# Transformer layer with attention, gated mixing and a top-4 mixture of experts

A Trainium2 kernel in Tile, and a series of changes to it. Each change is traced through the code, then its result is given.

The layer builds two mixing branches and their projections with fp32 operands split into high and low F32R parts, then normalizes, routes each of 512 tokens to four of 32 experts, and builds the index table `gidx` and the weight table `wslot`. `moe` unrolls the experts. SP streams weight units into nine landing buffers, ACT and DVE split them into ten rotating tiles, and PE multiplies them with the transposed rows of each expert. The first 128 rows of an expert always run; further passes of 128 or 64 rows run inside `tc.If` blocks on a three-bit level per expert, with rows gathered by Pool into `xg[0]` and `xg[1]` and activations parked in `actd`. Outputs of the experts before the last are added into `ysum` by indirect DMA, and the last expert leads into the final normalization. Tile derives the semaphores from the tiles each instruction touches, while `queue` and `after` pin the issue order of the splits and the pending work.

## The inputs

The reference program's inputs, by name, type and shape:

~~~text
x: float32 [1, 512, 1024]
c: float32 [1, 1024]
w_ada: float32 [1, 1024, 6144]
b_ada: float32 [1, 6144]
w_in: float32 [1, 1024, 7680]
gm_ln_g: float32 [1, 512]
gm_ln_b: float32 [1, 512]
gm_w_s: float32 [1, 8, 128, 128]
gm_b_s: float32 [1, 8, 128]
w_branch_a: float32 [1, 512, 1024]
w_branch_b: float32 [1, 512, 1024]
w_out: float32 [1, 1024, 1024]
rel_bias: float32 [32, 24]
ln1_g: float32 [1, 1024]
ln1_b: float32 [1, 1024]
w_router: float32 [1, 1024, 32]
b_router: float32 [1, 32]
w_gate: float32 [1, 32, 1024, 1024]
b_gate: float32 [1, 32, 1024]
w_up: float32 [1, 32, 1024, 1024]
b_up: float32 [1, 32, 1024]
w_down: float32 [1, 32, 1024, 1024]
b_down: float32 [1, 32, 1024]
ln2_g: float32 [1, 1024]
ln2_b: float32 [1, 1024]
~~~

## The kernel

This version passes the check below. Parts that the changes do not touch are left out, as marked.

~~~python
from collections import namedtuple
from contextlib import ExitStack, contextmanager
from functools import partial
import numpy as np
import concourse.bass as bass
import concourse.tile as tile
from concourse import mybir
F32 = mybir.dt.float32
F32R = mybir.dt.float32r
BF = mybir.dt.bfloat16
I32 = mybir.dt.int32
U32 = mybir.dt.uint32
AF = mybir.ActivationFunctionType
ALU = mybir.AluOpType
AX = mybir.AxisListType.X
ET = mybir.EngineType
PSUM = bass.MemoryType.PSUM
DRAM = bass.MemoryType.DRAM
P = 128
H = P // 2
T = 512
D = 1024
KT = D // P
NE = 32
TOPK = 4
ALPHA = 2.0 ** 0.25
EPS = 1e-5
NEG = -1e30
LIMIT = 7.0
SEGS = (383, 255, 255)
SEG0 = (0, 383, 638)
OOB = 70000.0
NLAND = 9
# ... lines 34 to 40 left out
    def bucket(d):
        return d if d < 16 else 15 + int((edges <= d).sum())
# ... lines 43 to 58 left out
def layer(tc, I, out, dump=None, n_exp=NE):
    nc = tc.nc
    V, S, G, PE, SP = nc.vector, nc.scalar, nc.gpsimd, nc.tensor, nc.sync
    main = ExitStack()
    dram = main.enter_context(tc.tile_pool(name="dram", bufs=1, space=DRAM))
    cp = main.enter_context(tc.tile_pool(name="cp", bufs=1))
    land = main.enter_context(tc.tile_pool(name="land", bufs=4))
    splA = main.enter_context(tc.tile_pool(name="splA", bufs=4))
    o0d = dram.tile([T, 528], F32, name="o0d")
    rowd = dram.tile([4, D], F32, name="rowd")
    h2d = dram.tile([T, D], F32, name="h2d")
    ysum = dram.tile([T, D], F32, name="ysum")
    actd = [dram.tile([P, D], F32, name=f"actd{j}") for j in range(3)]
    toep = [dram.tile([8, P, n], F32, name=f"toep{g}") for g, n in enumerate(SEGS)]
    cst = cp.tile([P, 2 * P], F32, name="cst_s")
# ... lines 74 to 76 left out
    ones = cp.tile([P, P], F32, name="ones")
    G.memset(ones, 1.0)
    epsT = cp.tile([P, 1], F32, name="epsT")
    G.memset(epsT, EPS)
    inorder = cp.tile([P, 4], I32, name="inorder")
    G.iota(inorder, pattern=[[P, 4]], base=0, channel_multiplier=1)
    balld = dram.tile([96, 2 * D], BF, name="balld")
    selb = cp.tile([96, NE], BF, name="selb")
    gidx = cp.tile([P, P], I32, name="gidx")
    wslot = cp.tile([P, P], F32, name="wslot")
    levw = cp.tile([1, 8], I32, name="levw")
    xrow = cp.tile([P, D], F32, name="xrow")
    G.memset(xrow, 0.0)
    ysv = ysum.rearrange("(r p) f -> p r f", p=P)
    def split_half(src, w, eng=V):
        hi = S.copy(w[:, 0], src)
        return hi, eng.tensor_tensor(w[:, 1], src, w[:, 0].bitcast(F32), op=ALU.subtract)
    def wload(ap, pool=None, eng=SP):
        t = (pool or land).tile([P, 2048], F32, name="land")
        eng.dma_start(t.rearrange("p (k f) -> p k f", k=ap.shape[1]), ap)
        return t
    def wsplit(t, alloc, eng=V):
        res = []
        for h in range(2):
            w = alloc(h)
            split_half(t[:, D * h:D * h + D], w, eng)
            res.append(w)
        return res
    def halfA(h):
        return splA.tile([P, 2, D], F32R, name="splA")
    def rstd_of(dst, var, bias=epsT, scale=1.0):
        root = S.activation(dst, var, AF.Sqrt, bias=bias, scale=scale)
        V.reciprocal(dst, dst)
        return root
    @contextmanager
    def after(*ins):
        with ExitStack() as es:
            for i in ins:
                es.enter_context(tc.issue_after(i.ins))
            yield
    def ln_stats(small, src, tag, *eps):
        n = src.shape[-1] // 512
        st = small.tile([P, n, 6], F32, name=tag + "st", bufs=2)
        for i in range(n):
            V.bn_stats(st[:, i], src[:, 512 * i:512 * i + 512])
        mv = small.tile([P, 2], F32, name=tag + "mv", bufs=2)
        V.bn_aggr(mv, st)
        rs = small.tile([P, 1], F32, name=tag + "rs", bufs=2)
        root = rstd_of(rs, mv[:, 1:2], *eps)
        return mv, rs, root
    def normalize(small, dst, src, mv, rs):
        nb = small.tile([P, 1], F32, name="nb", bufs=2)
        V.scalar_tensor_tensor(nb, mv[:, 0:1], -1.0, rs, op0=ALU.mult, op1=ALU.mult)
        S.activation(dst, src, AF.Identity, scale=rs, bias=nb)
    def hilo(dst_hi, dst_lo, src):
        return S.copy(dst_hi, src), V.tensor_tensor(dst_lo, src, dst_hi.bitcast(F32), op=ALU.subtract)
    def mm3(o, l, r, start, stop):
        PE.matmul(o, l[0], r[0], start=start, stop=False)
        PE.matmul(o, l[0], r[1], start=False, stop=False)
        return PE.matmul(o, l[1], r[0], start=False, stop=stop)
    front = ExitStack()
    big = front.enter_context(tc.tile_pool(name="big", bufs=4))
    fa = ExitStack()
    f = fa.enter_context(tc.tile_pool(name="f", bufs=1, side="right"))
    pA = fa.enter_context(tc.tile_pool(name="pA", bufs=1, space=PSUM))
    def b16(dt, *shape):
        return big.tile([P, *shape], dt, name="b16")
    def t2(shape=(512,)):
        return f.tile([P, *shape], F32, name="t2", bufs=22)
    def q4(dt=F32, shape=(D,), parts=P):
        return f.tile([parts, *shape], dt, name="q4", bufs=3)
    def mmt():
        return pA.tile([P, 512], F32, name="mm", bufs=4)
    def att():
        return pA.tile([P, 512], F32, name="at", bufs=2)
    def ptt():
        return pA.tile([P, 4, P], F32, name="pt", bufs=1)
    def pot():
        return pA.tile([P, 512], F32, name="po", bufs=1)
    cs = f.tile([P, KT], F32, name="cs")
    SP.dma_start(cs, I["c"].rearrange("o (p k) -> (o p) k", p=P))
    ce = f.tile([P, KT], F32, name="ce")
# ... lines 159 to 166 left out
    bada = f.tile([48, P], F32, name="bada")
# ... lines 168 to 181 left out
    st = f.tile([P, 4, 2, 6], F32, name="xst")
    mv = f.tile([P, 4, 2], F32, name="xmv")
    rs = f.tile([P, 4], F32, name="xrs")
# ... lines 185 to 191 left out
    bcol = f.tile([P, 48], F32, name="bcol")
# ... lines 193 to 195 left out
    modc = f.tile([P, 2, KT], F32, name="modc")
# ... lines 197 to 200 left out
    for hc in range(2):
# ... lines 202 to 219 left out
        for kt in range(4 * hc, 4 * hc + 4):
            pt = ptt() if kt % 2 else pA.tile([P, 4, P], F32, name="po", bufs=1)
# ... lines 222 to 227 left out
    def chunk(view, c0, nk=2):
        res = []
        for a in range(nk):
            res += wsplit(wload(view[:, 4 * a:4 * a + 4, c0:c0 + 512]), halfA)
        return res
    def projT(c0, evac):
        ps = [mmt() for _ in range(4)]
        for hu, w in enumerate(chunk(wiv, c0)):
            for cb in range(4):
                for k in range(2):
                    kt = 2 * hu + k
                    s = slice(k * 512 + cb * P, k * 512 + cb * P + P)
                    mm3(ps[cb], (w[:, 0, s], w[:, 1, s]), (hh[:, kt], hl[:, kt]), kt == 0, kt == KT - 1)
                if hu == 3:
                    evac(cb, ps[cb])
# ... lines 243 to 254 left out
    def ev_gelu(dst):
        def ev(b, ps):
            dst[b] = t2()
            S.activation(dst[b], ps, AF.Gelu_apprx_tanh)
        return ev
# ... lines 260 to 267 left out
    bsr = f.tile([8, P], F32, name="bada")
    SP.dma_start(bsr, I["gm_b_s"])
    bsT = f.tile([P, 8], F32, name="bsT")
# ... lines 271 to 276 left out
    for h in range(2):
        pt = ptt()
        for i in range(4):
            PE.transpose(pt[:, i], wsr[:, 4 * h + i], ident)
        S.copy(wsT[:, 4 * h:4 * h + 4], pt)
    projN(512, 1, ev_gelu(vt), early)
    vst = f.tile([P, 4, 6], F32, name="vst")
    vmv = f.tile([P, 4, 2], F32, name="vmv")
    vrs = f.tile([P, 4], F32, name="vrs")
# ... lines 286 to 296 left out
    for g in range(8):
        ps = pot()
        PE.matmul(ps[:, :256].rearrange("p (n c) -> p n c", n=4), wsT[:, g], vn[:, :, 64 * g:64 * g + 64],
                  start=True, stop=True)
        for n in range(4):
            V.scalar_tensor_tensor(ya[n][:, 64 * g:64 * g + 64], ps[:, 64 * n:64 * n + 64], bsT[:, g:g + 1],
# ... lines 303 to 305 left out
    relb = f.tile([33, 24], F32, name="relb")
# ... lines 307 to 309 left out
    for g in range(3):
        n = SEGS[g]
        ps = att()
        PE.matmul(ps[:8, :n], relb[:, 8 * g:8 * g + 8], ohb[:, SEG0[g]:SEG0[g] + n], start=True, stop=True)
        fv = f.tile([8, 512], F32, name="t2", bufs=22)
        S.copy(fv[:, :n], ps[:8, :n])
        G.dma_start(toep[g], fv[:, None, :n].to_broadcast([8, P, n]))
    def bias_tile(g, h0, nh, w):
        t = f.tile([P, nh, w], F32, name="bias", bufs=2)
        n = SEGS[g]
        SP.dma_start(t, bass.AP(tensor=toep[g].tensor, offset=toep[g].offset + h0 * P * n + 127,
                                ap=[[n - 1, P], [2 * P * n, nh], [1, w]]))
        return t
    yaT = b16(F32R, 2, 4, T)
    for db in range(4):
        pt = ptt()
        for n in range(4):
            PE.transpose(pt[:, n], ya[n][:, db * P:db * P + P], ident)
        src = pt.rearrange("p n (i r) -> p n i r", r=4)
        dh = yaT[:, 0, db].rearrange("p (r n i) -> p n i r", r=4, n=4)
        dl = yaT[:, 1, db].rearrange("p (r n i) -> p n i r", r=4, n=4)
# ... lines 331 to 333 left out
    def mod_row(m, i):
# ... lines 335 to 337 left out
        for h in range(2):
            ps = att()
            PE.matmul(ps[0:1], ones[:, 0:1], acc[:, 512 * h:512 * h + 512], start=True, stop=True)
            V.tensor_tensor(br[:, 512 * h:512 * h + 512], ps[0:1], br[:, 512 * h:512 * h + 512], op=ALU.add)
        if m == 4:
            V.tensor_scalar(br, br, 1.0, None, op0=ALU.add)
        G.dma_start(rowd[i:i + 1], br)
    stats = [f.tile([P, 4, 2, 8], F32, name=f"stats{g}") for g in range(3)]
    og = [[None] * 4 for _ in range(3)]
    def attention(g, between=()):
# ... lines 348 to 350 left out
        def ev_copy(dst, eng, perm):
# ... lines 352 to 361 left out
            return ev
        projN(base + 1024, 1 if g == 0 else 4, ev_copy(vv, S, False))
        if between:
            mod_row(*between.pop())
# ... lines 366 to 373 left out
        for j in range(8 // nh):
# ... lines 375 to 377 left out
            for b in range(4):
# ... lines 379 to 384 left out
                for i in range(nh):
                    h = h0 + 2 * i
                    r = slice(64 * (h % 2), 64 * (h % 2) + 64)
                    PE.matmul(sv[:, i], q[h // 2][r, b * P:b * P + P], k[h // 2][r, kc:kc + wv], start=True, stop=True)
                sc = f.tile([P, 512], F32, name="sc", bufs=2)
                scv = sc[:, :nh * wv].rearrange("p (h w) -> p h w", h=nh)
# ... lines 391 to 393 left out
                nm = f.tile([P, 4], F32, name="nm", bufs=3)
# ... lines 395 to 398 left out
                nt = nh * nkb
                pt = ptt()
                for i in range(nt):
                    PE.transpose(pt[:, i], sc[:, i * P:i * P + P], ident)
                pT = f.tile([P, 4, P], F32, name="pT", bufs=2)
                V.tensor_copy(pT[:, :nt], pt[:, :nt])
                po = pot()
                for i in range(nh):
# ... lines 407 to 419 left out
    for i, nm in enumerate(("b_gate", "b_up")):
        bA = q4(F32, (D,), 96)
        bB = f.tile([96, D], BF, name="t2", bufs=22)
# ... lines 423 to 431 left out
    sels = f.tile([96, NE], F32, name="sels")
# ... lines 433 to 448 left out
    def ev_brA(db, ps):
        S.copy(brA[:, db], ps)
    branch("w_branch_a", yaT, ev_brA)
    gt = [None] * 16
    def gates(c):
        def ev(cb, ps):
            t = t2()
            gt[4 * c + cb] = t
            S.copy(t.rearrange("p (r i) -> p i r", r=4), ps.rearrange("p (i r) -> p i r", r=4))
        projT(5632 + 512 * c, ev)
# ... lines 459 to 462 left out
    st0 = f.tile([P, 4, 16], F32, name="st0")
# ... lines 464 to 470 left out
    cg = f.tile([P, 3, 4, 8], F32, name="cg")
    mm_ = f.tile([P, 2, 4, 8], F32, name="mm_")
# ... lines 473 to 477 left out
    dd = f.tile([P, 3, 4, 8], F32, name="dd")
# ... lines 479 to 486 left out
    for r in range(4):
# ... lines 488 to 491 left out
        G.tensor_tensor(og[0][r], og[0][r], og[2][r], op=ALU.add)
        pt = ptt()
        for db in range(4):
            PE.transpose(pt[:, db], og[0][r][:, db * P:db * P + P], ident)
        hilo(ybT[:, 0, :, r * P:r * P + P], ybT[:, 1, :, r * P:r * P + P], pt)
    if dump:
        dump("y_b", og[0])
    gone = f.tile([P, 1], F32, name="gone")
# ... lines 500 to 509 left out
    def ev_brB(db, ps):
        t = gt[8 + db]
        V.tensor_tensor(t, ps, t, op=ALU.mult)
        (G if db < 5 else V).tensor_tensor(t, t, brA[:, db], op=ALU.add)
        hilo(mh[:, db], ml[:, db], t)
# ... lines 515 to 517 left out
    f = fb.enter_context(tc.tile_pool(name="f2", bufs=1, side="right", reuse_waits="tile"))
    pB = fb.enter_context(tc.tile_pool(name="pB", bufs=1, space=PSUM, reuse_waits="tile"))
    def r4(name, bufs=2):
        return f.tile([P, D], F32, name=name, bufs=bufs)
    wov = I["w_out"].rearrange("(kt p) f -> p kt f", p=P)
    wo = []
    for a in range(4):
# ... lines 525 to 527 left out
        else:
            w2 = big.tile([P, 2, 2, D], F32R, name="b16")
# ... lines 530 to 532 left out
    def row(nm, src):
        rows[nm] = r4("row_" + nm, 1)
        SP.dma_start(rows[nm], src[0].partition_broadcast(P))
# ... lines 536 to 545 left out
    col2 = f.tile([P, 2, KT], F32, name="col2")
    for i in range(2):
        SP.dma_start(col2[:, i], rowd[1 + i].rearrange("(k p) -> p k", p=P))
    wr = f.tile([P, KT, NE], F32, name="wr")
    SP.dma_start(wr, I["w_router"].rearrange("(kt p) e -> p kt e", p=P))
    brt = f.tile([1, NE], F32, name="brt")
    SP.dma_start(brt, I["b_router"])
    pl = pB.tile([P, NE], F32, name="pl", bufs=1)
    for kt in range(KT):
        PE.matmul(pl[0:1], col2[:, 1, kt:kt + 1], wr[:, kt], start=kt == 0, stop=kt == KT - 1)
    V.tensor_tensor(brt, pl[0:1], brt, op=ALU.add)
    V.tensor_tensor(wr, wr, col2[:, 0, :, None].to_broadcast([P, KT, NE]), op=ALU.mult)
    trib = f.tile([P, P], BF, name="trib")
    tri = f.tile([P, P], F32, name="pj", bufs=2)
    SP.dma_start(tri, I["cst"][:, 2 * P:3 * P])
    pow8 = f.tile([P, NE], F32, name="pow8")
# ... lines 562 to 564 left out
    oneb = f.tile([P, P], BF, name="oneb")
    V.memset(oneb, 1.0)
    val = f.tile([P, 4], F32, name="val")
    G.iota(val, pattern=[[P, 4]], base=1, channel_multiplier=1,
           allow_small_or_imprecise_dtypes=True)
    eps = {}
    for tag, sc in (("l1", ALPHA ** -2), ("l2", ALPHA ** 2)):
        eps[tag] = f.tile([P, 1], F32, name=tag + "eps")
# ... lines 573 to 575 left out
    pcnt = pB.tile([P, NE], F32, name="pcnt", bufs=1)
    ptab = pB.tile([P, P], F32, name="ptab", bufs=1)
    ptabw = pB.tile([P, 2 * P], F32, name="ptabw", bufs=1)
    ends = f.tile([P, 3], F32, name="ends")
# ... lines 580 to 582 left out
    def y_add(y, rows):
        G.indirect_dma_start(out=ysum, out_offset=bass.IndirectOffsetOnAxis(ap=rows, axis=0),
                             in_=y, in_offset=None, bounds_check=T - 1, oob_is_err=False, compute_op=ALU.add)
    def y_init(r, y, o):
        for n in range(2):
            s = slice(512 * n, 512 * n + 512)
            PE.matmul(o[n], bdn[:96, 1, P * r:P * r + P], bdn[:96, 0, s], start=True, stop=True)
            V.tensor_tensor(y[:, s], o[n], g2[:, s], op=ALU.mult)
        y_add(y, inorder[:, r:r + 1])
    def mix(r):
        t = ts[r]
        m = hs[r] = r4("h2", 4)
        ps = [pB.tile([P, 512], F32, name="mx", bufs=2) for _ in range(2)]
        def part(n, kts):
            s = slice(512 * n, 512 * n + 512)
            for kt in kts:
                mm3(ps[n], (mh[:, kt, r * P:r * P + P], ml[:, kt, r * P:r * P + P]),
                    (wo[kt][:, 0, s], wo[kt][:, 1, s]), kt == 0, kt == KT - 1)
        if r == 0:
            for kt in range(0, KT, 2):
                for n in range(2):
                    part(n, (kt, kt + 1))
        for n in range(2):
            if r:
                part(n, range(KT))
            s = slice(512 * n, 512 * n + 512)
            V.tensor_tensor(m[:, s], ps[n], rows["g1"][:, s], op=ALU.mult)
            V.scalar_tensor_tensor(t[:, s], t[:, s], ALPHA, m[:, s], op0=ALU.mult, op1=ALU.add)
    def row_stats(r, tag):
        if r > 1:
            mv, rs, root = ln_stats(f, ts[r], tag, eps[tag], sc[tag])
            nm = f.tile([P, 1], F32, name=tag + "nm", bufs=2)
            V.tensor_scalar(nm, mv[:, 0:1], -1.0, None, op0=ALU.mult)
            return nm, rs, root
        sm = f.tile([P, 4], F32, name=tag + "sm", bufs=2)
# ... lines 618 to 621 left out
        rs = f.tile([P, 1], F32, name=tag + "rs", bufs=2)
        V.reciprocal(rs, sm[:, 3:4])
        return sm[:, 1:2], rs, root
    def norms(r):
        t = ts[r]
        nm, rs, _ = row_stats(r, "l1")
        V.scalar_tensor_tensor(t, t, nm, rows["ln1_g"], op0=ALU.add, op1=ALU.mult)
        V.scalar_tensor_tensor(t, t, rs, rows["ln1_b"], op0=ALU.mult, op1=ALU.add)
        SP.dma_start(ysv[:, r], t)
        nm, rs, root = row_stats(r, "l2")
        h = hs[r]
        norm = V.tensor_scalar(h, t, nm, rs, op0=ALU.add, op1=ALU.mult)
        return norm, root
    def route(r):
        h = hs[r]
        hT = f.tile([P, KT, P], F32, name="h2T", bufs=1)
        for a in range(2):
            pt = pB.tile([P, 4, P], F32, name="pt2", bufs=2)
            for i in range(4):
                kt = 4 * a + i
                PE.transpose(pt[:, i], h[:, kt * P:kt * P + P], ident)
            (V.tensor_copy if a and r > 1 else S.copy)(hT[:, 4 * a:4 * a + 4], pt)
        G.tensor_tensor(h, h, rows["sc2"], op=ALU.mult)
        G.tensor_tensor(h, h, rows["sh2"], op=ALU.add)
        SP.dma_start(h2v[:, r], h)
        pl = pB.tile([P, NE], F32, name="pl", bufs=1)
        for kt in range(KT):
            PE.matmul(pl, hT[:, kt], wr[:, kt], start=kt == 0, stop=False)
        PE.matmul(pl, ones[0:1, :], brt, start=False, stop=True)
        lg = f.tile([P, NE], F32, name="lg", bufs=2)
        V.tensor_copy(lg, pl)
        if dump:
            dump(f"lg{r}", lg)
        v8 = f.tile([P, 8], F32, name="v8", bufs=2)
        i8 = f.tile([P, 8], U32, name="i8", bufs=1)
        V.max(v8, lg)
        V.max_index(i8, v8, lg)
        ef = f.tile([P, TOPK], F32, name="ef", bufs=2)
        V.tensor_copy(ef, i8[:, :TOPK])
        oh = f.tile([P, TOPK, NE], F32, name="oh", bufs=2)
        V.tensor_tensor(oh, iota_e[:, None, :].to_broadcast([P, TOPK, NE]), ef[:, :, None].to_broadcast([P, TOPK, NE]),
                        op=ALU.is_equal)
        ohb_ = f.tile([P, NE], BF, name="ohbf", bufs=4)
        with nc.allow_low_precision("zeros and ones"):
            V.tensor_reduce(ohb_, oh.rearrange("p k e -> p e k"), op=ALU.add, axis=AX)
        ohs.append(ohb_)
        pp = pB.tile([P, NE], F32, name="pl", bufs=1)
        for i in range(r):
            PE.matmul(pp, oneb, ohs[i], start=i == 0, stop=False)
        PE.matmul(pp, trib, ohb_, start=r == 0, stop=True)
        PE.matmul(pcnt, oneb, ohb_, start=r == 0, stop=r == 3)
        pos = f.tile([P, TOPK], F32, name="pos", bufs=2)
        pj = f.tile([P, TOPK, NE], F32, name="pj", bufs=2)
        V.tensor_tensor(pj, oh, pp[:, None, :].to_broadcast([P, TOPK, NE]), op=ALU.mult)
        V.tensor_reduce(pos, pj, op=ALU.add, axis=AX)
        bg = f.tile([P, TOPK, 3], F32, name="bg", bufs=1)
        V.tensor_tensor(bg, pos[:, :, None].to_broadcast([P, TOPK, 3]), ends[:, None, :].to_broadcast([P, TOPK, 3]),
                        op=ALU.is_ge)
        bk = f.tile([P, 3, TOPK], F32, name="bk", bufs=4)
# ... lines 681 to 683 left out
        A = f.tile([P, TOPK, P], F32R, name="tA", bufs=2)
        V.tensor_tensor(A, iota[:, None, :].to_broadcast([P, TOPK, P]), bk[:, 2, :, None].to_broadcast([P, TOPK, P]),
                        op=ALU.is_equal)
        C = f.tile([P, TOPK, P], F32R, name="tC", bufs=2)
        V.tensor_tensor(C, iota[:, None, :].to_broadcast([P, TOPK, P]), bk[:, 1, :, None].to_broadcast([P, TOPK, P]),
                        op=ALU.is_equal)
        Av = f.tile([P, TOPK, P], F32R, name="tV")
# ... lines 691 to 693 left out
        def weights():
            nv = f.tile([P, 1], F32, name="nv", bufs=1)
            V.tensor_scalar(nv, v8[:, 0:1], -1.0, None, op0=ALU.mult)
            tw = f.tile([P, TOPK], F32, name="tw", bufs=2)
            td = f.tile([P, 1], F32, name="td", bufs=1)
# ... lines 699 to 701 left out
            twh = f.tile([P, 2, TOPK], F32R, name="twh", bufs=2)
            hilo(twh[:, 0], twh[:, 1], tw)
            wc = f.tile([P, TOPK, NE], F32, name="pj", bufs=2)
            V.tensor_tensor(wc, oh, tw[:, :, None].to_broadcast([P, TOPK, NE]), op=ALU.mult)
            ws = f.tile([P, NE], F32, name="lg", bufs=2)
            V.tensor_reduce(ws, wc.rearrange("p k e -> p e k"), op=ALU.add, axis=AX)
            w3 = f.tile([P, 3, NE], F32R, name="oh", bufs=2)
            hilo(w3[:, 0], w3[:, 2], ws)
            S.copy(w3[:, 1], w3[:, 0].bitcast(F32))
            pt = pB.tile([P, 4, P], F32, name="pt2", bufs=2)
            PE.transpose(pt[:96, 0], w3.bitcast(F32).rearrange("p a e -> p (a e)"), ident)
            S.copy(bdn[:96, 1, P * r:P * r + P], pt[:96, 0])
            W = f.tile([P, TOPK, 2, P], F32R, name="tW")
            for k in range(TOPK):
# ... lines 716 to 730 left out
    landB = main.enter_context(tc.tile_pool(name="landB", bufs=NLAND - 4, reuse_waits="tile"))
    splB = main.enter_context(tc.tile_pool(name="splB", bufs=2, reuse_waits="tile"))
    gp = main.enter_context(tc.tile_pool(name="gp", bufs=1, reuse_waits="tile"))
    g2 = gp.tile([P, D], F32, name="g2")
    SP.dma_start(g2, rowd[3].partition_broadcast(P))
    yrow = gp.tile([P, D], F32, name="yrow")
    bdn = halfA(0)
    for q in range(3):
        SP.dma_start(xrow[32 * q:32 * q + 32], I["b_down"])
    S.copy(bdn[:96, 0], xrow[:96])
    G.tensor_tensor(bdn[32:64, 0], xrow[32:64], bdn[32:64, 0].bitcast(F32), op=ALU.subtract)
    norms(2)
    norm, root = norms(3)
    for w in wts[:2]:
        w()
    y_init(0, xrow, [pB.tile([P, 512], F32, name="mx", bufs=2) for _ in range(2)])
    wts.append(route(2))
    wts.append(route(3))
    tf = f.tile([P, P], F32, name="pj", bufs=2)
# ... lines 750 to 752 left out
    lw = f.tile([1, 2, 4], F32, name="lw")
    for q, n in enumerate((64, 16)):
        lv = f.tile([1, 2, NE], F32, name="lv", bufs=2)
# ... lines 756 to 764 left out
    wl = f.tile([P, P], F32, name="oh", bufs=2)
# ... lines 766 to 773 left out
    early, late = (norm, root), (last_dve, last_act)
    moe(tc, nc, I, n_exp, main, xrow, land, splA, landB, splB, wload, split_half, hilo, mm3, h2d, ysum, actd, gidx, wslot, balld, selb, levw, ident, ysv, g2, yrow, y_init, y_add, inorder, out, epsT, after, early, late)
    main.close()
def moe(tc, nc, I, E, main, xrow, land, splA, landB, splB, wload, split_half, hilo, mm3, h2d, ysum, actd, gidx, wslot, balld, selb, levw, ident, ysv, g2, yrow, y_init, y_add, inorder, out, epsT, after, early, late):
    V, S, G, PE, SP = nc.vector, nc.scalar, nc.gpsimd, nc.tensor, nc.sync
    ms = ExitStack()
    sb = ms.enter_context(tc.tile_pool(name="moe", bufs=1, side="right", reuse_waits="tile"))
    splC = ms.enter_context(tc.tile_pool(name="splC", bufs=4, reuse_waits="tile"))
    ps = ms.enter_context(tc.tile_pool(name="pM", bufs=1, space=PSUM, reuse_waits="tile"))
    def lev_words(engs, q=0):
        return [nc.values_load(levw[0:1, i:i + 1], engines=engs, min_val=0, max_val=(1 << 24) - 1,
                               skip_runtime_bounds_check_because="a sum of eight three-bit fields")
                for i in range(q, q + 4)]
    words = lev_words([ET.PE, ET.Activation, ET.DVE, ET.Pool])
    wordsP = lev_words([ET.Pool])
    wordsQ = lev_words([ET.Pool], 4)
    views = [I[n].rearrange("e (kt p) f -> e p kt f", p=P) for n in ("w_gate", "w_up", "w_down")]
# ... lines 791 to 798 left out
    L, W = {}, {}
    nsp = [0]
    def load(u, eng=SP):
        pool = land if u % NLAND < 4 else landB
        e, st, m, a = units[u]
        if m < 2:
            L[u] = wload(views[m][e, :, 4 * a:4 * a + 4, 512 * st:512 * st + 512], pool, eng)
        else:
            L[u] = wload(views[2][e, :, 2 * a:2 * a + 2, :], pool, eng)
    def do_split(u, eng=V, reload=True, halves=(0, 1)):
        if u >= len(units):
            return
        t = L[u]
        W.setdefault(u, [])
        for h in halves:
            i = nsp[0] % 10
            nsp[0] += 1
            pool = splA if i < 4 else splB if i < 6 else splC
            w = pool.tile([P, 2, D], F32R, name="splA" if i < 4 else "splB")
            ins = split_half(t[:, D * h:D * h + D], w, eng)
            W[u].append(w)
        if len(W[u]) == 2:
            L.pop(u)
            if reload and u + NLAND < len(units) - 4:
                load(u + NLAND)
            if u + NLAND >= len(units):
                fin.load(u + NLAND - len(units))
        return ins
    ball = sb.tile([96, 2 * D], BF, name="ball")
    xg = [sb.tile([P, D], F32, name=f"xg{i}") for i in range(2)]
    def gather(t, e, j, n=P):
        c = e * 4 + j
        G.indirect_dma_start(out=t[:n], out_offset=None, in_=h2d,
                             in_offset=bass.IndirectOffsetOnAxis(ap=gidx[:n, c:c + 1], axis=0),
                             bounds_check=T - 1, oob_is_err=False)
    def used(e, f):
        q = field(wordsQ, e)
        def pick(lo, hi):
            if hi - lo == 1:
                return f(16 * hi)
            mid = (lo + hi) // 2
            with tc.If(q < mid, preferred_fallthrough_block=True) as c:
                pick(lo, mid)
            with c.Else():
                pick(mid, hi)
        pick(0, 8)
    def ptile():
        return ps.tile([P, 512], F32, name="mm", bufs=6)
    def pttile():
        return ps.tile([P, 4, P], F32, name="ptm", bufs=2)
    def tr_split(src, n, dst, pts=None, half=False):
        for b in range(0, n, 4):
            pt = pts[b // 4] if pts else pttile()
            for i in range(4):
                PE.transpose(pt[:, i], src[:, (b + i) * P:(b + i) * P + P], ident)
            if half:
                ins = hilo(dst[:, 0, b:b + 4, :H], dst[:, 0, b:b + 4, H:], pt[:, :, :H])
            else:
                ins = hilo(dst[:, 0, b:b + 4], dst[:, 1, b:b + 4], pt)
        return ins
    def bias(o, e, m, h, start=True):
        n = o.shape[0]
        PE.matmul(o, selb[:, e:e + 1].to_broadcast([96, n]), ball[:, m * D + h * 512:m * D + h * 512 + 512],
                  start=start, stop=False)
    def mm(o, x, kt, w, start, stop, half):
        if half:
            PE.matmul(o, x[:, 0, kt], w[0], start=start, stop=False)
            return PE.matmul(o, x[:, 0, kt], w[1], start=False, stop=stop)
        return mm3(o, (x[:, 0, kt], x[:, 1, kt]), w, start, stop)
    def gu_unit(u, xT, o, half=False):
        e, st, m, a = units[u]
        for k in range(4):
            w = W[u][k // 2]
            c = slice((k % 2) * 512, (k % 2) * 512 + 512)
            kt = 4 * a + k
            mm(o, xT, kt, (w[:, 0, c], w[:, 1, c]), half and kt == 0, kt == KT - 1, half)
            if half and kt == 0:
                bias(o[:H], e, m, st, False)
    def d_unit(u, aT, o, half=False):
        e, st, m, a = units[u]
        for k in range(2):
            w = W[u][k]
            ft = 2 * a + k
            for n in range(2):
                c = slice(n * 512, n * 512 + 512)
                end = mm(o[n], aT, ft, (w[:, 0, c], w[:, 1, c]), ft == 0, ft == KT - 1, half)
        return end
    def tmp(name, bufs=1):
        return sb.tile([P, 512], F32, name=name, bufs=bufs)
    def y_out(e, j, o, y, half=False):
        c = e * 4 + j
        for n in range(2):
            ins = S.activation(y[:, n * 512:n * 512 + 512], o[n], AF.Copy, scale=wslot[:, c:c + 1])
        G.tensor_tensor(y, y, g2, op=ALU.mult)
        if j:
            n = H if half else P
            y_add(y[:n], gidx[:n, c:c + 1])
        else:
            used(e, lambda n: y_add(y[:n], gidx[:n, c:c + 1]))
        return ins
    def field(ws, e):
        return (ws[e // 8] >> (3 * (e % 8))) & 7
    def further(e, st, u0, lev, levP, fin=None):
        X = {}
        def both(dst, o, t):
            S.copy(t[H:], o[H:])
            V.tensor_tensor(dst[:H], o[:H], t[H:], op=ALU.add)
        def body(j, half):
            xe, act = X["xe"], actd[j - 1].rearrange("p (s f) -> p s f", s=2)
            rows = xg[(j - 1) % 2]
            if st == 2 and j == 3:
                G.dma_start(rows, actd[2])
            o = [X["o"][(2 * j + n) % 3] for n in range(2)]
            if st < 2:
                for n in range(0 if half else 2):
                    bias(o[n], e, n, st)
            tr_split(rows, KT, xe, X["pt"], half)
            if st < 2:
                if j == 1 and not half:
                    with tc.If(levP > 5, preferred_fallthrough_block=True):
                        gather(rows, e, 3)
                for q in range(2):
                    gu_unit(u0 + q, xe, o[0], half)
                ac = X["gx"]
                if half:
                    both(ac, o[0], ac)
                V.tensor_scalar(ac, ac if half else o[0], LIMIT, None, op0=ALU.min)
                S.activation(ac, ac, AF.Gelu_apprx_sigmoid)
                for q in range(2, 4):
                    gu_unit(u0 + q, xe, o[1], half)
                if half:
                    both(o[1], o[1], ac)
                V.tensor_scalar(o[1], o[1], LIMIT, -LIMIT, op0=ALU.min, op1=ALU.max)
                V.scalar_tensor_tensor(ac, o[1], 1.0, ac, op0=ALU.add, op1=ALU.mult)
                G.dma_start(act[:, st], ac)
            else:
                for q in range(4):
                    d_unit(u0 + q, xe, o, half)
                for n in range(2 if half else 0):
                    both(o[n], o[n], rows[:, 512 * n:512 * n + 512])
                if fin:
                    fin.fetch(j, fin.free[:, 0])
                    fin.add(j, o, fin.free[:, 0], rows)
                    fin.spread("t")
                    fin.root("t")
                    fin.centre()
                    fin.settle(j)
                else:
                    y_out(e, j, o, rows, half)
        def nest(j):
            with tc.If(lev > 2 * j - 1, preferred_fallthrough_block=True):
                if j == 1:
                    X["o"] = [ptile() for _ in range(3)]
                    X["xe"] = sb.tile([P, 2, KT, P], F32R, name="xe")
                    if st < 2:
                        X["gx"] = tmp("gx")
                    X["pt"] = [pttile(), pttile()]
                with tc.If(lev > 2 * j, preferred_fallthrough_block=True) as more:
                    body(j, False)
                    if j < 3:
                        nest(j + 1)
                with more.Else():
                    body(j, True)
        nest(1)
    SA = 1
    for u in range(NLAND):
        load(u)
    with after(*early):
        for u in range(SA):
            do_split(u, G, reload=False)
    gather(xrow, 0, 0)
    G.dma_start(ball, balld)
    for u in range(SA):
        load(u + NLAND, G)
    for r, y in ((1, xg[0]), (2, xg[1]), (3, yrow)):
        y_init(r, y, [ptile() for _ in range(2)])
    with after(*late):
        do_split(SA)
    xT = sb.tile([P, 2, KT, P], F32R, name="xT")
    with after(*tr_split(xrow, KT, xT)):
        for u in range(SA + 1, SA + 4):
            do_split(u)
    if E > 1:
        gather(xrow, 1, 0)
    pend = []
    fin = None
    order = {}
    Last = namedtuple("Last", "ins")
    def queue(*fs):
        for f in fs:
            with after(*order.values()):
                ins = f()
            for i in ins if isinstance(ins, (tuple, list)) else (ins,):
                order[i.ins.engine] = i
    def ahead(u, *halves, eng=V):
        if u < len(units) and len(W.get(u, ())) < 2:
            queue(lambda: do_split(u, eng, halves=halves or (0, 1)))
    def rows_ahead(e, levP):
        with tc.If(levP > 1, preferred_fallthrough_block=True):
            gather(xg[0], e, 1)
            with tc.If(levP > 3, preferred_fallthrough_block=True):
                gather(xg[1], e, 2)
    def flush():
        queue(*pend)
        pend.clear()
    class Finish:
        def __init__(self):
            self.t, self.x, self.tail = {}, {}, []
            c = slice(4 * NE - 4, 4 * NE)
            self.src, self.dst = (sb.tile([P, 4], I32, name=n) for n in ("fsrc", "fdst"))
            gf, gr = (sb.tile([P, 4], F32, name=n) for n in ("gf", "gr"))
# ... lines 1010 to 1018 left out
        def slot(self, n):
            n += len(units)
            t = (land if n % NLAND < 4 else landB).tile([P, 2, D], F32, name="land")
            return t[:, 0], t[:, 1]
        def late(self, k):
            return load(len(units) - 4 + k, SP if k else G)
        def line(self, *fs):
            for f in fs:
                with after(*self.tail):
                    n = len(nc.cur_bb.bb.instructions)
                    f()
                self.tail = [Last(i) for i in nc.cur_bb.bb.instructions[n:] if i.engine == ET.SP][-1:]
        def row(self, r):
            SP.dma_start(self.x[r], ysv[:, r])
        def load(self, k):
            if k == 0:
                self.ln_g, self.ln_b = self.slot(0)
                self.x[0] = xrow
                self.line(partial(self.row, 0), partial(SP.dma_start, self.ln_g, I["ln2_g"][0].partition_broadcast(P)),
                          partial(SP.dma_start, self.ln_b, I["ln2_b"][0].partition_broadcast(P)), partial(self.late, 1))
            elif k == 1:
                self.x[1], self.x[2] = self.slot(1)
                self.line(partial(self.late, 2), partial(self.row, 1), partial(self.row, 2), partial(self.late, 3))
            elif k == 2:
                self.x[3], self.x[4] = self.slot(2)
                self.line(partial(self.row, 3))
                order[ET.Pool] = self.fetch(0, self.x[4])
        def fetch(self, j, x):
            return G.indirect_dma_start(out=x, out_offset=None, in_=ysum,
                                 in_offset=bass.IndirectOffsetOnAxis(ap=self.src[:, j:j + 1], axis=0),
                                 bounds_check=T - 1, oob_is_err=False)
        def spread(self, r):
            st, x = sb.tile([P, 2, 6], F32, name="fst", bufs=2), self.x[r]
            mv, rs, nb = (sb.tile([P, n], F32, name=f"fm{i}", bufs=3) for i, n in enumerate((2, 1, 1)))
            for n in range(2):
                V.bn_stats(st[:, n], x[:, 512 * n:512 * n + 512])
            self.t[r] = rs, nb, mv
            return V.bn_aggr(mv, st)
        def root(self, r):
            rs, _, mv = self.t[r]
            return S.activation(rs, mv[:, 1:2], AF.Sqrt, bias=epsT)
        def factors(self, r):
            rs, nb, mv = self.t[r]
            V.reciprocal(rs, rs)
            return V.scalar_tensor_tensor(nb, mv[:, 0:1], -1.0, rs, op0=ALU.mult, op1=ALU.mult)
        def sums(self, r):
            x, sm = self.x[r], sb.tile([P, 4], F32, name="fsm", bufs=2)
            S.activation(self.free[:, 1], x, AF.Identity, accum_out=sm[:, 0:1])
            S.activation(sm[:, 1:2], sm[:, 0:1], AF.Copy, scale=-1.0 / D)
            S.activation(self.free[:, 1], x, AF.Square, bias=sm[:, 1:2], accum_out=sm[:, 2:3])
            self.t[r] = sm[:, 1:2], sm[:, 3:4]
            return S.activation(sm[:, 3:4], sm[:, 2:3], AF.Sqrt, scale=1.0 / D, bias=epsT)
        def invert(self, r):
            rs = self.t[r][1]
            return V.reciprocal(rs, rs)
        def bias(self, r):
            nm, rs = self.t[r]
            self.t[r] = rs, nm
            return V.tensor_tensor(nm, nm, rs, op=ALU.mult)
        def norm(self, r):
            x = self.x[r]
            ins = S.activation(x, x, AF.Identity, scale=self.t[r][0], bias=self.t[r][1])
            G.tensor_tensor(x, x, self.ln_g, op=ALU.mult)
            ins = ins, G.tensor_tensor(x, x, self.ln_b, op=ALU.add)
            self.store(r)
            return ins
        def store(self, r):
            SP.dma_start(out.rearrange("(i r) f -> i r f", r=4)[:, r], self.x[r])
        def add(self, j, o, x, t):
            c = 4 * NE - 4 + j
            for n in range(2):
                s = slice(512 * n, 512 * n + 512)
                V.scalar_tensor_tensor(t[:, s], o[n], wslot[:, c:c + 1], g2[:, s], op0=ALU.mult, op1=ALU.mult)
                ins = V.tensor_tensor(t[:, s], t[:, s], x[:, s], op=ALU.add)
            self.x["t"] = t
            return ins
        def centre(self):
            t, (_, _, mv) = self.x["t"], self.t["t"]
            return V.scalar_tensor_tensor(t, t, mv[:, 0:1], self.ln_g, op0=ALU.subtract, op1=ALU.mult)
        def settle(self, j):
            t, (rs, _, _) = self.x["t"], self.t["t"]
            V.reciprocal(rs, rs)
            ins = V.scalar_tensor_tensor(t, t, rs, self.ln_b, op0=ALU.mult, op1=ALU.add)
            G.indirect_dma_start(out=out, out_offset=bass.IndirectOffsetOnAxis(ap=self.dst[:, j:j + 1], axis=0),
                                 in_=t, in_offset=None, bounds_check=T - 1, oob_is_err=False)
            return ins
        def shift(self, r):
            return V.scalar_tensor_tensor(self.x[r], self.x[r], self.t[r][0], self.ln_g, op0=ALU.add, op1=ALU.mult)
        def scale(self, r):
            ins = V.scalar_tensor_tensor(self.x[r], self.x[r], self.t[r][1], self.ln_b, op0=ALU.mult, op1=ALU.add)
            self.store(r)
            return ins
        def step(self, *fs):
            queue(*(partial(getattr(self, f), *a) for f, *a in fs))
        def stage(self, u0, aT, o):
            step = self.step
# ... lines 1115 to 1120 left out
            step(("root", 1), ("factors", 1))
            with after(end):
                flush()
            ahead(u0 + 2, 1)
# ... lines 1125 to 1129 left out
            self.free = sb.tile([P, 2, KT, P], F32R, name="xT").bitcast(F32).rearrange("p a k b -> p a (k b)")
# ... lines 1131 to 1133 left out
    for e in range(E):
        lev, levP = field(words, e), field(wordsP, e)
        aT = sb.tile([P, 2, KT, P], F32R, name="aT")
        if e == 0:
            rows_ahead(0, levP)
        else:
            with tc.If(field(wordsP, e - 1) > 1, preferred_fallthrough_block=True):
                rows_ahead(e, levP)
        if e + 1 < E:
            with tc.If(levP < 2, preferred_fallthrough_block=True):
                rows_ahead(e + 1, field(wordsP, e + 1))
        if e == NE - 1:
            fin = Finish()
        for st in range(2):
            u0 = 12 * e + 4 * st
            if st == 1:
                with tc.If(levP > 5, preferred_fallthrough_block=True):
                    gather(xg[0], e, 1)
            pg, pu, ga = ptile(), ptile(), tmp("ga")
            bias(pg, e, 0, st)
            if e == NE - 1 and st == 0:
                flush()
                fin.late(0)
# ... lines 1157 to 1171 left out
            queue(lambda: V.tensor_scalar(pu, pu, LIMIT, -LIMIT, op0=ALU.min, op1=ALU.max),
                  lambda: V.scalar_tensor_tensor(ga, pu, 1.0, ga, op0=ALU.add, op1=ALU.mult))
            pend.append(lambda a=ga, st=st, aT=aT: tr_split(a, 4, aT[:, :, 4 * st:4 * st + 4]))
            further(e, st, u0, lev, levP)
            for q in range(4):
                W.pop(u0 + q)
        with tc.If(levP > 1, preferred_fallthrough_block=True):
            G.dma_start(xg[0], actd[0])
            with tc.If(levP > 3, preferred_fallthrough_block=True):
                G.dma_start(xg[1], actd[1])
        u0 = 12 * e + 8
        o = [ptile(), ptile()]
        if e == NE - 1:
            fin.stage(u0, aT, o)
            further(e, 2, u0, lev, levP, fin)
            break
        ahead(u0 + 1)
# ... lines 1189 to 1191 left out
        ahead(u0 + 2, 1)
        d_unit(u0 + 1, aT, o)
        ahead(u0 + 3)
        xT = sb.tile([P, 2, KT, P], F32R, name="xT")
        queue(lambda: tr_split(xrow, KT, xT))
        if e + 2 < E:
            used(e + 2, partial(gather, xrow, e + 2, 0))
        ahead(u0 + 4)
        d_unit(u0 + 2, aT, o)
        d_unit(u0 + 3, aT, o)
        pend.append(lambda e=e, o=o: y_out(e, 0, o, yrow))
        further(e, 2, u0, lev, levP)
        for q in range(4):
            W.pop(u0 + q)
    flush()
    ms.close()
_INS = ['x', 'c', 'w_ada', 'b_ada', 'w_in', 'gm_ln_g', 'gm_ln_b', 'gm_w_s', 'gm_b_s', 'w_branch_a', 'w_branch_b',
        'w_out', 'rel_bias', 'ln1_g', 'ln1_b', 'w_router', 'b_router', 'w_gate', 'b_gate', 'w_up', 'b_up', 'w_down',
        'b_down', 'ln2_g', 'ln2_b']
_ROWS = ('b_ada', 'ln1_g', 'ln1_b', 'ln2_g', 'ln2_b', 'b_router', 'c')
def _squeeze(name, ap):
    if name == 'rel_bias' or name in _ROWS:
        return ap
    return ap[0]
def kernel(**inputs):
    import concourse.bacc as bacc
    from concourse.bass_utils import run_bass_kernel_spmd
    nc = bacc.Bacc("TRN2", target_bir_lowering=False, num_devices=1)
    arrays, aps = {}, {}
    for name in _INS:
        a = np.ascontiguousarray(inputs[name])
        arrays[f"in_{name}_dram"] = a
        aps[name] = _squeeze(name, nc.dram_tensor(f"in_{name}_dram", a.shape, mybir.dt.from_np(a.dtype),
                                                  kind="ExternalInput").ap())
    for name, a in host_consts().items():
        arrays[f"in_{name}_dram"] = a
        aps[name] = nc.dram_tensor(f"in_{name}_dram", a.shape, mybir.dt.from_np(a.dtype), kind="ExternalInput").ap()
    out = nc.dram_tensor("out_0_dram", (1, T, D), F32, kind="ExternalOutput").ap()
    with tile.TileContext(nc) as tc:
        layer(tc, aps, out[0])
    r = run_bass_kernel_spmd(nc, [arrays], core_ids=[0])
    return r.results[0]["out_0_dram"]
~~~

## The check

Each version is built for the chip and then run in the instruction-level simulator with its race detector on. The run must end, and the outputs must be finite and agree with the reference within bounds. A version can fail by a data race (a PSUM bank conflict among them), a semaphore race, a deadlock, NaN or inf, wrong values, a read of memory that it has not written, or a refusal by the build. The simulator fills memory that was never written with NaN and refuses most reads of bytes that still belong to an earlier tile. Tile gives a tile its slot at its first write; tiles of one tag take their slots in the order in which the code first writes them, while other ready work may be reordered; a deadlock over slots is found when the kernel is built.

## Change 1, to the kernel above

~~~diff
--- before.py
+++ after.py
@@ -915,7 +915,7 @@
             tr_split(rows, KT, xe, X["pt"], half)
             if st < 2:
                 if j == 1 and not half:
-                    with tc.If(levP > 5, preferred_fallthrough_block=True):
+                    with tc.If(levP > 5, preferred_fallthrough_block=False):
                         gather(rows, e, 3)
                 for q in range(2):
                     gu_unit(u0 + q, xe, o[0], half)
@@ -946,7 +946,7 @@
                 else:
                     y_out(e, j, o, rows, half)
         def nest(j):
-            with tc.If(lev > 2 * j - 1, preferred_fallthrough_block=True):
+            with tc.If(lev > 2 * j - 1, preferred_fallthrough_block=False):
                 if j == 1:
                     X["o"] = [ptile() for _ in range(3)]
                     X["xe"] = sb.tile([P, 2, KT, P], F32R, name="xe")
@@ -994,9 +994,9 @@
         if u < len(units) and len(W.get(u, ())) < 2:
             queue(lambda: do_split(u, eng, halves=halves or (0, 1)))
     def rows_ahead(e, levP):
-        with tc.If(levP > 1, preferred_fallthrough_block=True):
+        with tc.If(levP > 1, preferred_fallthrough_block=False):
             gather(xg[0], e, 1)
-            with tc.If(levP > 3, preferred_fallthrough_block=True):
+            with tc.If(levP > 3, preferred_fallthrough_block=False):
                 gather(xg[1], e, 2)
     def flush():
         queue(*pend)
@@ -1137,17 +1137,17 @@
         if e == 0:
             rows_ahead(0, levP)
         else:
-            with tc.If(field(wordsP, e - 1) > 1, preferred_fallthrough_block=True):
+            with tc.If(field(wordsP, e - 1) > 1, preferred_fallthrough_block=False):
                 rows_ahead(e, levP)
         if e + 1 < E:
-            with tc.If(levP < 2, preferred_fallthrough_block=True):
+            with tc.If(levP < 2, preferred_fallthrough_block=False):
                 rows_ahead(e + 1, field(wordsP, e + 1))
         if e == NE - 1:
             fin = Finish()
         for st in range(2):
             u0 = 12 * e + 4 * st
             if st == 1:
-                with tc.If(levP > 5, preferred_fallthrough_block=True):
+                with tc.If(levP > 5, preferred_fallthrough_block=False):
                     gather(xg[0], e, 1)
             pg, pu, ga = ptile(), ptile(), tmp("ga")
             bias(pg, e, 0, st)
@@ -1175,9 +1175,9 @@
             further(e, st, u0, lev, levP)
             for q in range(4):
                 W.pop(u0 + q)
-        with tc.If(levP > 1, preferred_fallthrough_block=True):
+        with tc.If(levP > 1, preferred_fallthrough_block=False):
             G.dma_start(xg[0], actd[0])
-            with tc.If(levP > 3, preferred_fallthrough_block=True):
+            with tc.If(levP > 3, preferred_fallthrough_block=False):
                 G.dma_start(xg[1], actd[1])
         u0 = 12 * e + 8
         o = [ptile(), ptile()]
~~~

The change sets `preferred_fallthrough_block=False` in place of `True` on nine `tc.If` blocks around the gathers, the `actd` loads and the bodies in `nest`. Two things are to be checked: whether each block still runs exactly when its condition holds, and whether the semaphore waits and tile slots agree after each block on both the taken and the skipped path.

In each edited line the condition reads as it did: `levP > 5`, `lev > 2 * j - 1`, `levP > 1`, `levP > 3`, `field(wordsP, e - 1) > 1` and `levP < 2`. The keyword beside it, by its name, says which block should fall through the branch; it is not part of the test. No edited block has an `Else`. The two-armed ones, `lev > 2 * j` with `more.Else()` and `q < mid` with `c.Else()`, keep their lines. Every body runs for the same levels.

No printed line of the loop sets a semaphore by hand; the waits follow from what a block reads and writes, and that is unchanged. The gathers and the `actd` loads write `xg[0]` and `xg[1]`, allocated once before the loop, so they take no new slot. `nest(1)` takes three `mm` tiles, one `xe`, two `ptm` and, when `st < 2`, one `gx`. Beside the two tiles of `o`, unread while `y_out` sits in `pend`, that is five of six `mm` slots and two of two `ptm`. A block is scheduled as one unit, so the taken and the skipped path leave the same slots free.

Verdict: it passes the check.

Result: the version passed the check.

## Change 2, to the kernel above

~~~diff
--- before.py
+++ after.py
@@ -994,9 +994,9 @@
         if u < len(units) and len(W.get(u, ())) < 2:
             queue(lambda: do_split(u, eng, halves=halves or (0, 1)))
     def rows_ahead(e, levP):
-        with tc.If(levP > 1, preferred_fallthrough_block=True):
+        with tc.If(levP > 0, preferred_fallthrough_block=False):
             gather(xg[0], e, 1)
-            with tc.If(levP > 3, preferred_fallthrough_block=True):
+            with tc.If(levP > 1, preferred_fallthrough_block=False):
                 gather(xg[1], e, 2)
     def flush():
         queue(*pend)
@@ -1137,10 +1137,10 @@
         if e == 0:
             rows_ahead(0, levP)
         else:
-            with tc.If(field(wordsP, e - 1) > 1, preferred_fallthrough_block=True):
+            with tc.If(field(wordsP, e - 1) > 0, preferred_fallthrough_block=False):
                 rows_ahead(e, levP)
         if e + 1 < E:
-            with tc.If(levP < 2, preferred_fallthrough_block=True):
+            with tc.If(levP < 1, preferred_fallthrough_block=False):
                 rows_ahead(e + 1, field(wordsP, e + 1))
         if e == NE - 1:
             fin = Finish()
~~~

The change lowers the level thresholds in `rows_ahead` and on its two guarded calls in the expert loop, and sets `preferred_fallthrough_block=False` on those four blocks. Two things are to be checked: whether every expert whose further passes run finds its rows in `xg[0]` and `xg[1]`, and whether the gathers added at lower levels overwrite no rows still to be read.

`body(1, ...)` needs `lev > 1` and reads `xg[0]`; `body(2, ...)` needs `lev > 3` and reads `xg[1]`. `rows_ahead` now fills `xg[0]` at levels 1 to 7 and `xg[1]` at levels 2 to 7, which covers both. Expert 0 calls it directly. For a later expert, `field(wordsP, e - 1) > 0` at its own start and `levP < 1` one trip earlier test the same field, and exactly one of them is true. `rows_ahead` therefore runs once for each expert.

The added gathers fill `xg[0]` at level 1 and `xg[1]` at levels 2 and 3, where that expert runs no pass on that tile. At an expert's own start, the previous expert's readers of the tile stand earlier in the code, and the tile dependency orders them. The early call runs only in a trip at level 0. There the `lev > 1` bodies, the `levP > 5` gathers and the `levP > 1` load of `actd[0]` are all skipped, so nothing overwrites the rows before expert `e + 1` reads them.

Verdict: it passes the check.

Result: the version passed the check.

## Change 3, on top of change 2

~~~diff
--- before.py
+++ after.py
@@ -994,9 +994,9 @@
         if u < len(units) and len(W.get(u, ())) < 2:
             queue(lambda: do_split(u, eng, halves=halves or (0, 1)))
     def rows_ahead(e, levP):
-        with tc.If(levP > 0, preferred_fallthrough_block=False):
+        with tc.If(levP > 1, preferred_fallthrough_block=True):
             gather(xg[0], e, 1)
-            with tc.If(levP > 1, preferred_fallthrough_block=False):
+            with tc.If(levP > 3, preferred_fallthrough_block=True):
                 gather(xg[1], e, 2)
     def flush():
         queue(*pend)
@@ -1137,17 +1137,17 @@
         if e == 0:
             rows_ahead(0, levP)
         else:
-            with tc.If(field(wordsP, e - 1) > 0, preferred_fallthrough_block=False):
+            with tc.If(field(wordsP, e - 1) > 1, preferred_fallthrough_block=True):
                 rows_ahead(e, levP)
         if e + 1 < E:
-            with tc.If(levP < 1, preferred_fallthrough_block=False):
+            with tc.If(levP < 2, preferred_fallthrough_block=True):
                 rows_ahead(e + 1, field(wordsP, e + 1))
         if e == NE - 1:
             fin = Finish()
         for st in range(2):
             u0 = 12 * e + 4 * st
             if st == 1:
-                with tc.If(levP > 5, preferred_fallthrough_block=True):
+                with tc.If(levP > 2, preferred_fallthrough_block=False):
                     gather(xg[0], e, 1)
             pg, pu, ga = ptile(), ptile(), tmp("ga")
             bias(pg, e, 0, st)
@@ -1175,9 +1175,9 @@
             further(e, st, u0, lev, levP)
             for q in range(4):
                 W.pop(u0 + q)
-        with tc.If(levP > 1, preferred_fallthrough_block=True):
+        with tc.If(levP > 0, preferred_fallthrough_block=False):
             G.dma_start(xg[0], actd[0])
-            with tc.If(levP > 3, preferred_fallthrough_block=True):
+            with tc.If(levP > 1, preferred_fallthrough_block=False):
                 G.dma_start(xg[1], actd[1])
         u0 = 12 * e + 8
         o = [ptile(), ptile()]
@@ -1195,7 +1195,7 @@
         xT = sb.tile([P, 2, KT, P], F32R, name="xT")
         queue(lambda: tr_split(xrow, KT, xT))
         if e + 2 < E:
-            used(e + 2, partial(gather, xrow, e + 2, 0))
+            gather(xrow, e + 2, 0)
         ahead(u0 + 4)
         d_unit(u0 + 2, aT, o)
         d_unit(u0 + 3, aT, o)
~~~

The change restores `rows_ahead` and its guards, lowers the thresholds for the second gather into `xg[0]` and the `actd` loads, and gathers all 128 rows into `xrow`. Two things are to be checked: whether the full gather leaves `xrow` with valid rows for expert `e + 2`, and whether at every level `xg[0]` and `xg[1]` hold the rows that the next reader expects.

`gather(xrow, e + 2, 0)` takes the default `n=P`, the form already used for experts 0 and 1. It stands behind `tr_split(xrow, KT, xT)`, which reads the old rows. A row number above 511 moves nothing under `oob_is_err=False`, so the finite row already there stays. `xrow` holds.

`rows_ahead` is back at `levP > 1` and `levP > 3`, and the `levP > 2` gather copies the same `e, 1` rows again at levels 3 to 5. The `actd` loads differ: `xg[1]` now takes `actd[1]` at `levP > 1`. Only `body(2, ...)` writes `actd[1]`, and `nest` reaches it at `lev > 3`. Take an expert at level 2 or 3 with none above 3 before it. Its `body(1, ...)` fills both halves of `actd[0]`, so the outer load is clean. The inner load reads an `actd[1]` that nothing has written, all NaN.

At level 1 the outer load also overwrites rows of expert `e + 1`, gathered early under `levP < 2`. Once `actd[0]` is written those are finite wrong rows, visible only in the final comparison; the NaN read comes sooner.

Verdict: it produces NaN or inf.

Result: the version produced NaN or inf.

~~~text
NonfiniteError: actd1_71 has 131072 nan elements, 100%
~~~

## Change 4, on top of change 1

~~~diff
--- before.py
+++ after.py
@@ -994,9 +994,9 @@
         if u < len(units) and len(W.get(u, ())) < 2:
             queue(lambda: do_split(u, eng, halves=halves or (0, 1)))
     def rows_ahead(e, levP):
-        with tc.If(levP > 1, preferred_fallthrough_block=False):
+        with tc.If(levP > 0, preferred_fallthrough_block=False):
             gather(xg[0], e, 1)
-            with tc.If(levP > 3, preferred_fallthrough_block=False):
+            with tc.If(levP > 1, preferred_fallthrough_block=False):
                 gather(xg[1], e, 2)
     def flush():
         queue(*pend)
@@ -1137,10 +1137,10 @@
         if e == 0:
             rows_ahead(0, levP)
         else:
-            with tc.If(field(wordsP, e - 1) > 1, preferred_fallthrough_block=False):
+            with tc.If(field(wordsP, e - 1) > 0, preferred_fallthrough_block=False):
                 rows_ahead(e, levP)
         if e + 1 < E:
-            with tc.If(levP < 2, preferred_fallthrough_block=False):
+            with tc.If(levP < 1, preferred_fallthrough_block=False):
                 rows_ahead(e + 1, field(wordsP, e + 1))
         if e == NE - 1:
             fin = Finish()
~~~

The change lowers the four level thresholds that decide when `rows_ahead` runs and which of `xg[0]` and `xg[1]` it fills. Two things are to be checked: whether the gathers now issued at lower levels use only written `gidx` entries and destroy no live rows, and whether the two guards in the expert loop still have each expert's needed rows gathered before `further` reads them.

`gidx` is one `[P, P]` tile that the printed lines of `moe` only read, with column `e * 4 + j`: 32 experts use columns 0 to 127. The added reads are column `4e + 1` at level 1 and `4e + 2` at levels 2 and 3. Whole columns are already read regardless of the count, as in `gather(xrow, 0, 0)`. With `bounds_check=T - 1, oob_is_err=False`, an index beyond 511 moves nothing and any other copies a row of `h2d`. Both tiles were filled by `y_init` before the loop, so they stay finite. At level 1 no pass reads `xg[0]`, and at levels 2 and 3 none reads `xg[1]`; the previous expert's readers of both tiles stand earlier in the code than the call at an expert's start, and the tile dependency orders them, so no live row is lost.

The guards are `field(wordsP, e - 1) > 0` at an expert's start and `levP < 1` in the trip before. On one field these are complements, so `rows_ahead` runs once for each later expert; expert 0 calls it outright. The early call falls in a level 0 trip, where the gathers at `levP > 5`, the `actd` loads at `levP > 1` and every `nest` body are skipped. From level 2 `xg[0]`, and from level 4 `xg[1]`, is therefore ready for `further`.

Verdict: it passes the check.

Result: the version passed the check.
